# A change to a kernel

A Trainium2 kernel in Tile. Each change is traced through the code before it is run; then its result is given, and at the end why.

## The inputs

From the reference program:

~~~python
D_MODEL = 1024
BATCH = 1
SEQ = 256
DEPTH = 2
CHUNK = 64
Q_BLOCK = 128
D_FF = 2816
NORM_EPS = 1e-6
A_HEADS = 4
A_QK_DIM = 64
A_V_DIM = 2 * A_QK_DIM
A_WIDTH = A_HEADS * A_V_DIM
A_COLS = 3 * A_WIDTH
B_HEAD_DIM = 64
B_WIDTH = D_MODEL - A_WIDTH
B_HEADS = B_WIDTH // B_HEAD_DIM
B_DECAY_RANK = 64
B_A_RANK = 64
B_GATE_RANK = 128
B_VRES_RANK = 32
B_LN_EPS = 64e-5
B_COLS = 3 * B_WIDTH + B_DECAY_RANK + B_A_RANK + B_GATE_RANK
B_SPLITS = [B_WIDTH, 2 * B_WIDTH, 3 * B_WIDTH, 3 * B_WIDTH + B_DECAY_RANK,
            3 * B_WIDTH + B_DECAY_RANK + B_A_RANK]
EVEN_IN = A_COLS + B_COLS
C_HEADS = 4
C_QK_DIM = D_MODEL // C_HEADS
C_V_DIM = 2 * C_QK_DIM
C_QK_WIDTH = C_HEADS * C_QK_DIM
C_V_WIDTH = C_HEADS * C_V_DIM
ODD_IN = 2 * C_QK_WIDTH + 2 * C_V_WIDTH
N_EVEN = (DEPTH + 1) // 2
N_ODD = DEPTH // 2
kernel_name = 'hybrid_diffattn_rwkv7_retention_macaron'
~~~

The reference program's inputs, by name, type and shape:

~~~text
x: float32 [1, 256, 1024]
norms: float32 [2, 6, 1024]
ffn_wgu: float32 [2, 2, 1024, 5632]
ffn_wd: float32 [2, 2, 2816, 1024]
even_w_in: float32 [1, 1024, 3328]
even_w_out: float32 [1, 1024, 1024]
diff_lam: float32 [1, 4, 64]
diff_subln: float32 [1, 128]
rwkv_mu: float32 [1, 1792]
rwkv_vec: float32 [1, 7, 512]
rwkv_w_up: float32 [1, 64, 512]
rwkv_a_up: float32 [1, 64, 512]
rwkv_g_up: float32 [1, 128, 512]
rwkv_v0: float32 [0, 512]
rwkv_v_down: float32 [0, 512, 32]
rwkv_v_up: float32 [0, 32, 512]
odd_w_in: float32 [1, 1024, 6144]
odd_w_out: float32 [1, 2048, 1024]
~~~

## The kernel

This version passes the check below. Parts that the changes do not touch are left out, as marked.

~~~python
import math
from contextlib import ExitStack
import numpy as np
import concourse.bass as bass
import concourse.tile as tile
from concourse import mybir
F32 = mybir.dt.float32
F32R = mybir.dt.float32r
BF16 = mybir.dt.bfloat16
AF = mybir.ActivationFunctionType
ALU = mybir.AluOpType
AX = mybir.AxisListType
PSUM = bass.MemoryType.PSUM
P = 128
# ... lines 15 to 18 left out
EPS = 1e-6
# ... lines 20 to 24 left out
NRAW0, FIRST = 12, 56
CONSTANTS = 40
# ... lines 27 to 42 stand in the diff
    at, n = {}, 0
    for name, w in spec:
        at[name] = (n, n + w)
        n += w
    return at, n
C0, C0_N = _columns([("ident", 128)])
# ... lines 49 to 54 left out
PR, PR_N = _columns(
# ... lines 56 to 86 left out
def _layout(inputs):
    a = {n: np.asarray(v) for n, v in inputs.items()}
    f = np.float32
    def cols(w, k_tiles=4):
        k, n = w.shape
        return w.reshape(-1, k_tiles, P, n).transpose(0, 2, 1, 3).reshape(-1, P, k_tiles * n)
    def ffn(l, j, i):
# ... lines 94 to 98 left out
        dn = cols(a["ffn_wd"][l, j], 2)
        out = []
        for c in range(NCH):
            out += [gu[c, 0], gu[c, 1]]
            if c:
                out.append(dn[c - 1])
        return out + [dn[NCH - 1]]
    def even():
        w, out = a["even_w_in"][0], []
        b0 = 1536
        at = {"k": b0 + 512, "r": b0, "v": b0 + 1024, "q2": 0, "k2": 512, "v2": 1024}
        for c in EVEN_ORDER:
            if c == "low":
                out += list(cols(w[:, b0 + 1536 :], 8))
            elif c in ("q2", "k2"):
# ... lines 114 to 120 stand in the diff
        def ch(c):
            return list(cols(w[:, c : c + 512]))
        def head(c):
            return list(cols(w[:, c : c + 256], 8))
        for h in range(4):
            out += ch(2048 + h * 512) + ch(4096 + h * 512)
            if h:
                out += wo[2 * h - 2 : 2 * h]
# ... lines 129 to 131 left out
        return out + wo[6:8]
    units = []
    for i, (kind, l, j) in enumerate(PLAN):
        units += ffn(l, j, i) if kind == "ffn" else even() if kind == "even" else odd()
# ... lines 136 to 145 left out
    s, _ = PR["mu_s"]
# ... lines 147 to 152 left out
    s, _ = PR["r_k"]
# ... lines 154 to 175 left out
class Trunk:
# ... lines 177 to 185 left out
        self.even_cm = tc.tile_pool(name="even", bufs=1)
        self.even_p = self.even_cm.__enter__()
        self.first_cm = tc.tile_pool(name="first", bufs=NRAW0)
        self.first_p = self.first_cm.__enter__()
        c0 = self.sb.tile([P, P + PR_N], F32, name="c0")
        self.ident, self.par = c0[:, :P], c0[:, P:]
# ... lines 192 to 202 left out
        self.pos = [0, 0]
# ... lines 204 to 210 left out
    def hx(self, b):
        return self.sb.tile([P, 512], F32R, tag=f"hx{b}", name="hx", bufs=2)
    def small(self, n, name, bufs=4):
        return self.sb.tile([P, n], F32, tag=name, name=name, bufs=bufs)
    def ps(self, tag, name="ps"):
        return self.ps_p.tile([P, 512], F32, tag=tag, name=name)
    def tp(self, name="tp"):
        return self.ps("tp", name)
# ... lines 219 to 226 left out
    def pump(self):
        nc = self.nc
        at = min(self.pos)
        lim = min(2 * self.n_units, 2 * at + (NW if at > 5 else 6))
        while self.n_split < lim:
            while self.n_dma < min(2 * self.n_units, self.n_split + (NRAW0 if self.n_dma < FIRST else NRAW)):
                i = self.n_dma
                for b, q in self.ahead.pop(i, ()):
                    c = slice(q * 512, q * 512 + 512)
                    nc.sync.dma_start(out=self.x[b][:, c], in_=self.io["x"][b * P : (b + 1) * P, c])
                r = (self.first_p if i < FIRST else self.raw_p).tile([P, 1024], F32, tag="raw", name="raw")
# ... lines 238 to 245 left out
            r = self.raws.pop(i)
            h = self.w_p.tile([P, 1024], F32R, tag="wh", name="wh")
            l = self.w_p.tile([P, 1024], F32R, tag="wl", name="wl")
            n = 512 if i < SPLIT else 1024
            for c in range(0, 1024, n):
                c = slice(c, c + n)
                nc.scalar.copy(out=h[:, c], in_=r[:, c])
# ... lines 253 to 259 stand in the diff
        k0 = 0 if first else 8 - n
        mm = self.nc.tensor.matmul
        for i in range(n):
            h, l = w[2 * i // n]
            c = slice(i % (n // 2) * width, (i % (n // 2) + 1) * width)
            kt = k0 + i
# ... lines 266 to 271 stand in the diff
        mm = self.nc.tensor.matmul
        for n in range(2):
            for t in range(2):
                wh, wl = w[t]
                c = slice(n * 512, n * 512 + 512)
# ... lines 277 to 283 stand in the diff
            o = ps[:, t * 256 : t * 256 + 256]
            for kt in range(8):
                h, l = w[kt // 4]
                c = slice(kt % 4 * 256 + t * P, kt % 4 * 256 + t * P + P)
# ... lines 288 to 293 stand in the diff
        mm = self.nc.tensor.matmul
        for kt in range(8):
            h, l = w[kt // 4]
            c = slice(kt % 4 * 256 + t * P, kt % 4 * 256 + t * P + P)
            both = self.xp[:, kt].rearrange("p a b t -> p (a b t)")
            mm(ps, lhsT=h[:, c], rhs=both, start=kt == 0, stop=False)
            mm(ps[:, :256], lhsT=l[:, c], rhs=both[:, :256], start=False, stop=kt == 7)
        return ps
    def joined(self, u, out):
        for t in range(2):
            ps = self.proj_parts(u, t)
# ... lines 305 to 316 stand in the diff
            nc.vector.tensor_tensor(out=hl, in0=tp[:, :256], in1=hh.bitcast(F32), op=ALU.subtract)
        else:
            nc.scalar.mul(out=hh, in_=tp[:, :256], mul=g)
            nc.vector.scalar_tensor_tensor(
                out=hl, in0=tp[:, :256], scalar=g, in1=hh.bitcast(F32), op0=ALU.mult, op1=ALU.subtract
            )
        return [v.rearrange("p (a t) -> p a t", a=2) for v in (hh, hl)]
    def power(self, v, eps, n=1, name="rs"):
        s = self.small(n, "pw_in")
        r = self.small(n, name, bufs=6)
# ... lines 327 to 343 left out
    def pre_(self, b, gi):
        nc, x = self.nc, self.x[b]
        xh, xl = self.xh[:, :, b], self.xl[:, :, b]
        for q in range(2):
            tp = self.tp()
            for i in range(4):
                kt = q * 4 + i
                nc.tensor.transpose(tp[:, i * P : (i + 1) * P], x[:, kt * P : (kt + 1) * P], self.ident)
            for i in range(4):
                kt = q * 4 + i
# ... lines 354 to 368 left out
        tp = self.tp()[:, :P]
        self.nc.tensor.matmul(tp, lhsT=rw, rhs=self.ident, start=True, stop=True)
        self.nc.scalar.copy(out=self.rsb[:, b], in_=tp)
# ... lines 372 to 377 left out
    def post(self, b, acc, gi, half, rs=None):
        with self.tc.high_priority(LIFT_POST):
            self.post_(b, acc, gi, half, rs)
    def post_(self, b, acc, gi, half, rs):
# ... lines 382 to 394 left out
        rs = self.power2(ss, EPS * s * s, "rsp")
# ... lines 396 to 400 left out
    def ffn(self, b, u, l, j):
# ... lines 402 to 405 left out
        xT, rs = self.pre(b, gi), None
        acc = None
        hT, h = {}, {}
        def turn(c):
            hT[c] = self.turn(b, h.pop(c).rearrange("p (a t) -> p a t", a=2))
        for c in range(NCH + 1):
            if c == 3:
                self.gpost(gi)
            if c < NCH and not c0 <= c < c1:
# ... lines 415 to 417 left out
                if rs is None:
                    rs = self.rstd(b)
# ... lines 420 to 434 left out
            elif c < NCH:
                if b == 0:
                    while 1 not in J:
                        yield "wait"
# ... lines 439 to 463 left out
            if acc is None:
                acc = [self.ps(f"ac{b}") for _ in range(2)]
# ... lines 466 to 478 left out
    def odd(self, b, u, l, j):
        nc, mx, S = self.nc, self.mix, self.shared
        gi = l * 3 + 1
        xT, rs = self.pre(b, gi), None
# ... lines 483 to 489 left out
        acc = None
        ms, hT = {}, {}
        def chunk():
# ... lines 493 to 496 left out
            if rs is None:
                rs = self.rstd(b)
# ... lines 499 to 502 left out
        def value(h, ps):
# ... lines 504 to 524 left out
        def turn(h, i):
            hT[h, i] = self.turn(b, ms[h].rearrange("p (a t) -> p a t", t=P)[:, 2 * i : 2 * i + 2])
        def out(h):
            nonlocal u, acc
            if acc is None:
                acc = [self.ps(f"ac{b}") for _ in range(2)]
# ... lines 531 to 538 left out
        for ps in chunk():
# ... lines 540 to 545 left out
        for ps in chunk():
            yield
        gate(0, ps)
        for c in range(2):
            for n in "qk":
                for h in (2 * c, 2 * c + 1):
                    if b == 0:
                        while "in1" not in S:
                            yield "wait"
# ... lines 555 to 590 left out
    def even(self, b, u, l, j):
        nc, mx, io = self.nc, self.mix, self.io
        gi = l * 3 + 1
        xT, rs = self.pre(b, gi), None
        self.gpost(gi)
        S = self.shared
# ... lines 597 to 609 left out
        def last_cols(parts):
            at = 0
            while at < len(parts):
# ... lines 613 to 616 left out
                at = to
        def shifted(parts, name):
            zm = T2("zm", 516).rearrange("p (a t) -> p a t", a=4)
            if b:
                first = S[f"last_{name}"]
            else:
                last = S[f"last_{name}"] = mx.tile([P, 4], F32, name=f"last_{name}")
                if name == "s":
                    V.memset(last, 0.0)
            n = len(parts)
            if b:
                V.tensor_copy(out=zm[:, :n, 0], in_=first[:, :n])
            else:
                V.memset(zm[:, :n, 0], 0.0)
            for src, mu, omu, dst, i in parts:
                r = src.shape[0]
                nc.scalar.mul(out=zm[:r, i, 1:], in_=src, mul=mu)
                V.scalar_tensor_tensor(
                    out=dst, in0=src, scalar=omu, in1=zm[:r, i, :P], op0=ALU.mult, op1=ALU.add
                )
            if not b:
                for r, c in last_cols(parts):
                    V.tensor_copy(out=last[:r, c], in_=zm[:r, c, P])
# ... lines 640 to 647 stand in the diff
                    for i in range(4)
# ... lines 649 to 661 stand in the diff
            nc.tensor.transpose(tp[:, 2 * P : 3 * P], z[:, 128:256], self.ident)
            low = T2("low")[:, : 3 * P].rearrange("p (a t) -> p a t", a=3)
            shifted(
                [
                    (tp[:64, 0:P], self.col("mu_s", 0, 64), om[:64, 8:9], low[:64, 0], 0),
                    (tp[:64, P : 2 * P], self.col("mu_s", 1, 64), om[:64, 9:10], low[:64, 1], 1),
                    (tp[:, 2 * P : 3 * P], self.col("mu_s", 2), om[:, 10:11], low[:, 2], 2),
# ... lines 669 to 671 left out
            nc.scalar.activation(out=low[:64, 0], in_=low[:64, 0], func=AF.Tanh)
            V.memset(low[64:65, 0:2], 1.0)
# ... lines 674 to 691 stand in the diff
            self.row(mu, R_MUV, 512)
# ... lines 693 to 698 left out
            v = mx.tile([P, 512], F32, tag=f"rv{b}", name="rv")
# ... lines 700 to 703 left out
        def keys(i, ps):
            rsb = self.rsb.rearrange("p b t -> p (b t)")[:, None, :].to_broadcast([P, 2, 256])
            V.tensor_tensor(
                out=kT[:, 2 * i : 2 * i + 2], in0=ps.rearrange("p (a t) -> p a t", a=2), in1=rsb, op=ALU.mult
            )
        def queries(i, ps):
            if i == 0:
                for n in range(2):
                    S[f"qT{n}"] = self.hx(n).bitcast(F32).rearrange("p (a t) -> p a t", a=4)
            p = ps.rearrange("p (a b t) -> p a b t", a=2, b=2)
            for h in (2 * i, 2 * i + 1):
                for n in range(2):
                    nc.scalar.mul(out=S[f"qT{n}"][:, h], in_=p[:, h % 2, n], mul=0.125 * 4.0 ** (h + 1))
        def values(ps):
# ... lines 718 to 788 stand in the diff
            yield
# ... lines 790 to 796 left out
    def even_setup(self):
        nc, mx, S = self.nc, self.mix, self.shared
        V = nc.vector
        S.update(self.constants)
        om = mx.tile([P, 20], F32, name="om")
        for name, at, n in (("mu_k", 0, 4), ("mu_r", 4, 4), ("mu_s", 8, 3)):
            s = PR[name][0]
            V.tensor_scalar(
                out=om[:, at : at + n], in0=self.par[:, s : s + n], scalar1=-1.0, scalar2=1.0, op0=ALU.mult, op1=ALU.add
# ... lines 806 to 825 left out
        nl = mx.tile([P, 1], F32, name="nl")
# ... lines 827 to 830 left out
    def attention(self, b, qT, kT, rs):
        nc, mx, S = self.nc, self.mix, self.shared
        V, A, mm = nc.vector, nc.scalar, nc.tensor.matmul
        n, H = (b + 1) * P, 4 >> b
        d0 = CE["dist"][0] + 256 - n
        dist = S["ce"][:, None, d0 : d0 + n].to_broadcast([P, H, n])
        nsl = CE["nsl"][0]
        ss = self.small(4, "ss4", 2)
# ... lines 839 to 844 stand in the diff
                    r = slice(m * 64, m * 64 + 64)
                    mm(sp[m][:, i], lhsT=qT[r, h, :], rhs=kT[r, h, :n], start=True, stop=True)
            s = mx.tile([P, 2, H, n], F32, tag="s", name="s")
            for m in range(2):
                V.scalar_tensor_tensor(
                    out=s[:, m], in0=sp[m], scalar=rs[:, 0:1], in1=dist, op0=ALU.mult, op1=ALU.add
                )
            mxv = self.small(8, "mx", 2)[:, : 2 * H].rearrange("p (m h) -> p m h", m=2)
            V.tensor_reduce(out=mxv, in_=s, axis=AX.X, op=ALU.max)
            slopes = S["ce"][:, None, nsl + h0 : nsl + h0 + H].to_broadcast([P, 2, H])
            V.tensor_tensor(out=mxv, in0=mxv, in1=slopes, op=ALU.mult)
            sm = self.small(8, "sm", 2)[:, : 2 * H].rearrange("p (m h) -> p m h", m=2)
            for m in range(2):
                for i, h in enumerate(heads):
                    A.activation(
# ... lines 860 to 862 left out
            ri = self.small(8, "ri", 2)[:, : 2 * H].rearrange("p (m h) -> p m h", m=2)
            V.reciprocal(out=ri, in_=sm)
            V.tensor_tensor(out=ri[:, 1], in0=ri[:, 1], in1=S["nl"].to_broadcast([P, H]), op=ALU.mult)
            for i in range(H):
                A.mul(out=s[:, 1, i], in_=s[:, 1, i], mul=ri[:, 1, i : i + 1])
                V.scalar_tensor_tensor(
# ... lines 869 to 877 stand in the diff
                    c = (i * (b + 1) + k) * P
# ... lines 879 to 884 stand in the diff
                    mm(
                        op[:, i * P : (i + 1) * P], lhsT=pT[:, i, k], rhs=S[f"av{k}"][:, h * P : (h + 1) * P],
                        start=k == 0, stop=k == b,
                    )
# ... lines 889 to 900 stand in the diff
        ce = lambda name: S["ce"][:, CE[name][0] : CE[name][1]]
        om = S["om"]
        ar = mx.tile([P, 4, 2, P], F32, tag=f"ar{b}", name="ar")
        be = mx.tile([P, 4, P], F32, tag=f"be{b}", name="be")
        ka = mx.tile([P, 4, P], F32, tag=f"ka{b}", name="ka")
# ... lines 906 to 913 stand in the diff
                mm(pc[:, i], lhsT=th[:, t * P : (t + 1) * P], rhs=ce("ucum"), start=True, stop=True)
            w = mx.tile([P, 2, 2, P + 1], F32, tag="w", name="w")
            wx, wi = w[:, 0], w[:, 1]
            A.activation(out=wx, in_=pc, func=AF.Exp, scale=-KW)
            A.activation(out=wi, in_=pc, func=AF.Exp, scale=KW)
            kk = self.t2("kk")[:, : 2 * P].rearrange("p (a t) -> p a t", a=2)
            for i in range(2):
                t = 2 * g + i
                A.mul(out=kk[:, i], in_=fk[:, t], mul=self.col("k_k", t))
            V.scalar_tensor_tensor(out=be[:, T], in0=ta[:, T], scalar=1.0, in1=kk, op0=ALU.add, op1=ALU.mult)
            V.tensor_tensor(out=be[:, T], in0=be[:, T], in1=wi[:, :, 1:], op=ALU.mult)
            V.tensor_tensor(out=ar[:, T, 0], in0=kk, in1=wx[:, :, :P], op=ALU.mult)
            for i in range(2):
                t = 2 * g + i
                A.activation(
                    out=ta[:, t], in_=ta[:, t], func=AF.Identity, scale=om[:, 11 + t : 12 + t],
                    bias=om[:, 15 + t : 16 + t],
                )
            V.tensor_tensor(out=ta[:, T], in0=ta[:, T], in1=fk[:, T], op=ALU.mult)
            V.tensor_tensor(out=ka[:, T], in0=ta[:, T], in1=wi[:, :, 1:], op=ALU.mult)
            V.tensor_tensor(out=ar[:, T, 1], in0=fr[:, T], in1=wx[:, :, 1:], op=ALU.mult)
            nc.gpsimd.tensor_tensor(out=fr[:, T], in0=fr[:, T], in1=ta[:, T], op=ALU.mult)
# ... lines 936 to 941 stand in the diff
                mm(pn[:, 0, i], lhsT=kk[:, i], rhs=S["ce"][:, t : t + 2 * WIDE], start=True, stop=True)
                mm(pn[:, 1, i], lhsT=fr[:, 2 * g + i], rhs=self.par[:, s : s + 2 * WIDE], start=True, stop=True)
            n4 = lambda v: v.rearrange("p (i c) -> p i c", i=2)
            n = nd[:, 4 * g : 4 * g + 4]
# ... lines 946 to 951 stand in the diff
        V, G, A, mm = nc.vector, nc.gpsimd, nc.scalar, nc.tensor.matmul
        ce = lambda name: S["ce"][:, CE[name][0] : CE[name][1]]
        ac = lambda name: self.ps(f"ac{1 - b}", name)
        if b == 0:
            work = mx.tile([P, 4, 8, 64], F32, tag="work", name="work")
            nt, xy, XP, nf = (work[:, i] for i in range(4))
        else:
            nt, xy, XP, nf, s0 = (mx.tile([P, 8, 64], F32, tag=t, name="work") for t in ("th", "ta", "fk", "fr", "w"))
        h8 = lambda ap: ap.rearrange("p (h c) -> p h c", c=64)
        h32 = lambda ap: ap.rearrange("p (h c) -> p h c", c=32)
        pair = lambda name, n: [ac(name)[:, : 4 * n].rearrange("p (h c) -> p h c", h=4) for _ in range(2)]
        m32 = lambda name: ce(name)[:, None, :].to_broadcast([P, 8, 32])
        bc = lambda ap: ap[:, :, None].to_broadcast([ap.shape[0], ap.shape[1], 64])
        lo, hi = slice(0, 64), slice(64, 128)
        halves = (lo, hi)
        Q = [slice(32 * q, 32 * q + 32) for q in range(4)]
        vh = lambda h: S[f"v{b}"][:, h * 64 : h * 64 + 64]
        heads = [(h, halves[h % 2], h // 2) for h in range(8)]
        ar, be, ka, ends, nd, bon = F
        xy = xy.rearrange("p h c -> p (h c)")
        xx, yy = h32(xy[:, :256]), h32(xy[:, 256:])
        pp = XP[:, :, :32]
        Y = mx.tile([P, 8, P], F32, name=f"inv{b}")
# ... lines 975 to 977 left out
        G.memset(XP[Q[0], :, 32:], 0.0)
        pl = pair("pl", 64)
        for h, r, i in heads:
            for c in halves:
# ... lines 982 to 988 stand in the diff
                mm(px[Q[q], h], lhsT=nt[Q[q], h, Q[q % 2]], rhs=self.ident[Q[q], Q[q]], start=True, stop=True)
# ... lines 990 to 1009 stand in the diff
                mm(p1[Q[q + 1], h], lhsT=nt[Q[q], h, 32:], rhs=xx[Q[q], h], start=True, stop=True)
# ... lines 1011 to 1016 stand in the diff
                mm(p2[Q[q], h], lhsT=pp[Q[q + 1], h], rhs=yy[Q[q + 1], h], start=True, stop=True)
        for h in range(8):
            mm(po[Q[1], h], lhsT=yy[Q[1], h], rhs=pp[Q[1], h], start=True, stop=True)
        G.tensor_copy(out=XP[Q[1], :, 32:], in_=xx[Q[1]])
        A.copy(out=XP[Q[1], :, :32], in_=po[Q[1]])
        A.copy(out=Y[Q[0], :, Q[1]], in_=p2[Q[0]])
# ... lines 1023 to 1043 stand in the diff
            return t
        p = pair("pm", P)
# ... lines 1046 to 1054 stand in the diff
                yield
            sc = self.small(4, "sc", 2)
# ... lines 1057 to 1062 stand in the diff
            mm(pr[:, h], lhsT=mt[h % 2][:, i], rhs=vh(h), start=True, stop=not b)
# ... lines 1064 to 1092 stand in the diff
            p = pair("pk", P)
            for n, src in enumerate((ka, be)):
# ... lines 1095 to 1100 stand in the diff
                mm(o, lhsT=gt[h % 2][:, i - 2 * g], rhs=vh(h), start=True, stop=False)
                if b:
# ... lines 1103 to 1109 stand in the diff
        G.tensor_tensor(out=bv, in0=h8(S[f"v{b}"]), in1=bc(bon), op=ALU.mult)
        G.tensor_tensor(out=bv, in0=bv, in1=h8(lb), op=ALU.add)
        mean = self.small(8, "mean", 2)
        V.tensor_reduce(out=mean, in_=yc, axis=AX.X, op=ALU.add)
        V.tensor_scalar(out=mean, in0=mean, scalar1=1.0 / 64, scalar2=None, op0=ALU.mult)
        V.tensor_tensor(out=yc, in0=yc, in1=bc(mean), op=ALU.subtract)
        A.activation(out=sq, in_=yc, func=AF.Square, scale=0.125)
# ... lines 1117 to 1119 left out
        V.tensor_tensor(out=yc, in0=yc, in1=bc(r8), op=ALU.mult)
        V.tensor_tensor(out=yc, in0=yc, in1=h8(lw), op=ALU.mult)
        V.tensor_tensor(out=yc, in0=yc, in1=bv, op=ALU.add)
# ... lines 1123 to 1130 stand in the diff
            yield from getattr(self, kind)(b, u, l, j)
            u += SIZES[kind]
# ... lines 1133 to 1151 stand in the diff
            bounds[n] = s[0]
            n += SIZES[s[0]]
        ends = {n: None}
        for at in bounds:
            if at:
                ends[at] = None
# ... lines 1158 to 1165 stand in the diff
            if done[b] or waits[b]:
                return False
            if b == 1:
                return pos[1] < pos[0] or done[0]
            ahead = pos[0] - pos[1]
            if pos[0] in ends and pos[0] not in after_even and ahead:
# ... lines 1172 to 1190 stand in the diff
                    if self.first_p is not None:
                        self.first_cm.__exit__(None, None, None)
                        self.first_p = None
# ... lines 1194 to 1207 stand in the diff
                        self.even_cm.__exit__(None, None, None)
                        self.even_p = None
            except StopIteration:
                done[b] = True
# ... lines 1212 to 1215 left out
def kernel(**inputs):
    import concourse.bacc as _bacc
    from concourse.bass_utils import run_bass_kernel_spmd as _run
    arrays = {f"in_{n}_dram": v for n, v in _layout(inputs).items()}
    nc = _bacc.Bacc("TRN2", target_bir_lowering=False, num_devices=1)
    io = {
        n[3:-5]: nc.dram_tensor(n, v.shape, mybir.dt.from_np(v.dtype), kind="ExternalInput").ap()
        for n, v in arrays.items()
# ... lines 1224 to 1229 left out
~~~

## The check

Each version is built for the chip and then run in the instruction-level simulator with its race detector on. The run must end, and the outputs must be finite and agree with the reference within bounds. A version can fail by a data race, a semaphore race, a deadlock, NaN or inf, wrong values, a read of memory that it has not written, or a refusal by the build. The simulator fills memory that was never written with NaN and refuses most reads of bytes that still belong to an earlier tile. Tile gives a tile its slot at its first write; tiles of one tag take their slots in the order in which the code first writes them, while other ready work may be reordered; a deadlock over slots is found when the kernel is built.

## Change 1, to the kernel above

~~~diff
--- before.py
+++ after.py
@@ -27,16 +27,13 @@
 LAG = 3
 LAG0 = (6, 12)
 WIDE = 16
-LAGS = {"even": (7, 10, 2)}
 LIFT_PRE, LIFT_POST = 300, 100
 X = (0, 1, 2)
 SPLIT = 6
 JOINT = {None: (2, 11), 0: (1, 11)}
-LIFT = (200, 600, 600)
-RATE = (1, 1, 1.15)
-LANES = (2, 1, 0)
+LIFT = 600
 U_FFN, U_EVEN, U_ODD = 3 * NCH, 17, 32
-EVEN_ORDER = ("k", "r", "low", "q2", "k2", "v", "v2")
+EVEN_ORDER = ("k", "r", "low", "v", "q2", "k2", "v2")
 PLAN = [("ffn", 0, 0), ("even", 0, 0), ("ffn", 0, 1), ("ffn", 1, 0), ("odd", 1, 0), ("ffn", 1, 1)]
 SIZES = {"ffn": U_FFN, "even": U_EVEN, "odd": U_ODD}
 def _columns(spec):
@@ -114,7 +111,8 @@
                 out += [cols(w[:, i : i + 256], 8)[0] for i in (at[c], at[c] + 256)]
             else:
                 out += list(cols(w[:, at[c] : at[c] + 512]))
-        return out + list(cols(a["even_w_out"][0], 2))
+        wo = list(cols(a["even_w_out"][0], 2))
+        return out + wo[2:] + wo[:2]
     def odd():
         w, out = a["odd_w_in"][0], []
         wo = list(cols(a["odd_w_out"][0], 2))
@@ -253,7 +251,10 @@
                 nc.vector.tensor_tensor(out=l[:, c], in0=r[:, c], in1=h[:, c].bitcast(F32), op=ALU.subtract)
             self.split.setdefault(i // 2, []).append((h, l))
             self.n_split += 1
-    def proj(self, ps, u, first, last, xT, width=512):
+    def proj(self, *a):
+        for _ in self.proj_slices(*a):
+            pass
+    def proj_slices(self, ps, u, first, last, xT, width=512):
         w = self.split[u]
         xh, xl = xT
         n = 2048 // width
@@ -266,6 +267,8 @@
             mm(ps[:, :width], lhsT=xh[:, kt, :], rhs=h[:, c], start=first and i == 0, stop=False)
             mm(ps[:, :width], lhsT=xh[:, kt, :], rhs=l[:, c], start=False, stop=False)
             mm(ps[:, :width], lhsT=xl[:, kt, :], rhs=h[:, c], start=False, stop=last and i == n - 1)
+            if i == n // 2 - 1:
+                yield "slice", 1.4
     def outp(self, acc, u, hT, first, last):
         w = self.split[u]
         hh, hl = hT
@@ -277,7 +280,7 @@
                 mm(acc[n], lhsT=hh[:, t], rhs=wh[:, c], start=first and t == 0, stop=False)
                 mm(acc[n], lhsT=hh[:, t], rhs=wl[:, c], start=False, stop=False)
                 mm(acc[n], lhsT=hl[:, t], rhs=wh[:, c], start=False, stop=last and t == 1)
-    def proj_features(self, ps, u):
+    def features_slices(self, ps, u):
         w, xh, xl = self.split[u], self.xh, self.xl
         mm = self.nc.tensor.matmul
         for t in range(2):
@@ -288,6 +291,8 @@
                 mm(o, lhsT=h[:, c], rhs=xh[:, kt], start=kt == 0, stop=False)
                 mm(o, lhsT=h[:, c], rhs=xl[:, kt], start=False, stop=False)
                 mm(o, lhsT=l[:, c], rhs=xh[:, kt], start=False, stop=kt == 7)
+                if kt == 3 or (kt == 7 and not t):
+                    yield "slice", 1.4
     def proj_parts(self, u, t):
         ps = self.ps("mm")
         w = self.split[u]
@@ -305,12 +310,12 @@
             o = out[:, t * 256 : t * 256 + 256]
             self.nc.scalar.copy(out=o, in_=ps[:, 256:])
             self.nc.vector.tensor_tensor(out=o, in0=ps[:, :256], in1=o, op=ALU.add)
-    def turn(self, b, src, g=None):
+    def turn(self, b, src, g=None, into=None):
         nc = self.nc
         tp = self.tp()
         for t in range(2):
             nc.tensor.transpose(tp[:, t * P : (t + 1) * P], src[:, t], self.ident)
-        t = self.hx(b)
+        t = self.hx(b) if into is None else into
         hh, hl = t[:, :256], t[:, 256:]
         if g is None:
             nc.scalar.copy(out=hh, in_=tp[:, :256])
@@ -640,8 +645,10 @@
         om = S["om"]
         def feature(ps, name, mu, om_at):
             z = scaled(ps, T2("z"))
+            yield 0, 1.3
+            yield from self.room(2.6)
             tp = transposes(z, 4)
-            d = mx.tile([P, 4, P], F32, tag=f"f{name}", name=f"f{name}")
+            d = mx.tile([P, 4, P], F32, tag=f"av{'kr'.index(name)}" if b else f"f{name}", name=f"f{name}")
             shifted(
                 [
                     (tp[:, i * P : (i + 1) * P], self.col(mu, i), om[:, om_at + i : om_at + i + 1], d[:, i], i)
@@ -649,13 +656,16 @@
                 ],
                 name,
             )
-            return d
+            done[name] = d
+            yield 0.45, 0
         ups = S["ups"]
         kT = S["akT"]
         done = {}
         def low_rank(ps):
             z = T2("z")
             scaled(ps[:, :256], z[:, :256])
+            yield 0, 1.1
+            yield from self.room(2.2)
             tp = self.tp()
             nc.tensor.transpose(tp[:64, 0:P], z[:, 0:64], self.ident)
             nc.tensor.transpose(tp[:64, P : 2 * P], z[:, 64:128], self.ident)
@@ -674,18 +684,29 @@
             sxg = mx.tile([P, P], F32, tag=f"sxg{b}", name="sxg")
             nc.scalar.activation(out=sxg, in_=low[:, 2], func=AF.Tanh, scale=0.5)
             V.tensor_scalar(out=sxg, in0=sxg, scalar1=0.5, scalar2=0.5, op0=ALU.mult, op1=ALU.add)
+            yield 0.35, 3.2
+            while b and "formed0" not in S:
+                yield
+            yield from self.room(1.5)
             pw = self.tp("pw")
             mm(pw, lhsT=low[:65, 0], rhs=ups[:65, 0], start=True, stop=True)
             th = mx.tile([P, 512], F32, tag="th", name="th")
             nc.scalar.activation(out=th, in_=pw, func=AF.Tanh, scale=0.5)
             V.tensor_scalar(out=th, in0=th, scalar1=1.0, scalar2=None, op0=ALU.add)
+            yield 0.9, 0
+            yield from self.room(1.5)
             pa = self.tp("pa")
             for t in range(4):
                 mm(pa[:, t * P : (t + 1) * P], lhsT=ups[:65, 1, t * P : (t + 1) * P], rhs=low[:65, 1], start=True, stop=True)
             ta = mx.tile([P, 4, P], F32, tag="ta", name="ta")
             nc.scalar.activation(out=ta.rearrange("p a b -> p (a b)"), in_=pa, func=AF.Tanh, scale=0.5)
-            F = self.rwkv_features(b, done["k"], done["r"], th, ta)
-            S[f"core{b}"] = self.spawn(2 * b, self.rwkv(b, F, sxg))
+            yield 0.9, 0
+            while "k" not in done or "r" not in done:
+                yield
+            yield 0, 1.8
+            F = yield from self.rwkv_features(b, done["k"], done["r"], th, ta)
+            S[f"formed{b}"] = True
+            yield from self.rwkv(b, F, sxg)
         def value(ps):
             z = scaled(ps, T2("z"))
             zs, mu = T2("zs"), T2("mu")
@@ -718,71 +739,61 @@
             av = mx.tile([P, 512], F32, tag=f"av{b}", name="av")
             scaled(ps, av)
             S[f"av{b}"] = av
-        steps = {
+        jobs = {
             "k": lambda ps: feature(ps, "k", "mu_k", 0),
             "r": lambda ps: feature(ps, "r", "mu_r", 4),
-            "low": low_rank, "v": value, "v2": values,
+            "low": low_rank,
         }
-        left = None
         for c in EVEN_ORDER:
             if c in ("q2", "k2"):
                 for i in range(2):
                     if b == 0:
-                        while "in1" not in S:
-                            yield "wait"
                         ps = self.ps("mm")
-                        self.proj_features(ps, u)
+                        yield from self.features_slices(ps, u)
                         (queries if c == "q2" else keys)(i, ps)
+                        self.stream_took = 1.4
+                    else:
+                        self.stream_took = 0
                     u += 1
-                    if left:
-                        left()
-                        left = None
-                    if i:
-                        done[c] = True
-                        if "k2" in done and "q2" in done:
-                            done["att"] = self.spawn(1, self.attention(b, S[f"qT{b}"], kT, rs))
+                    if i and c == "k2":
+                        att = self.spawn(1 + 3 * b, self.attention(b, S[f"qT{b}"], kT, rs), 1.5)
                     yield
                 continue
             ps = self.ps("mm")
             if c != "low":
-                self.proj(ps, u, True, False, xT)
+                yield from self.proj_slices(ps, u, True, False, xT)
+                self.stream_took = 1.4
                 u += 1
-                if left:
-                    left()
                 if rs is None:
                     rs = self.rstd(b)
                 yield
-                self.proj(ps, u, False, True, xT)
-                if f"in{b}" not in S:
+                yield from self.proj_slices(ps, u, False, True, xT)
+                if c == EVEN_ORDER[0]:
                     self.spread(b, rs)
-                    S[f"in{b}"] = True
             else:
-                self.proj(ps, u, True, True, xT, 256)
-                if left:
-                    left()
+                yield from self.proj_slices(ps, u, True, True, xT, 256)
+            self.stream_took = 1.4
             u += 1
-            def left(c=c, ps=ps):
-                done[c] = steps[c](ps)
-            if c == "low" or c == EVEN_ORDER[-1]:
-                left()
-                left = None
+            if c in jobs:
+                job = self.spawn(2 * b, jobs[c](ps))
+                if c == "low":
+                    core = S[f"core{b}"] = job
+            else:
+                with self.tc.high_priority(LIFT):
+                    (value if c == "v" else values)(ps)
             if c == EVEN_ORDER[-1]:
                 S[f"through{b}"] = True
             yield
-        att, core = done["att"], S[f"core{b}"]
         def free():
             return S["core0"]["done"] if b else "through1" in S
         acc = None
-        for i, job in enumerate((att, att, core, core)):
-            while not job["done"] or (acc is None and not free()):
+        for i, job in enumerate((core, core, att, att)):
+            while not job["done"] or self.now < job["at"] or (acc is None and not free()):
                 yield "wait"
-            if i == 2:
-                mr = S[f"mr{b}"]
-                rest = [self.turn(b, mr[:, 2 * k : 2 * k + 2]) for k in range(2)]
-            hT = S.pop(f"att{b}{i}") if i < 2 else rest[i - 2]
             if acc is None:
                 acc = [self.ps(("mm", "ac1")[b]) for _ in range(2)]
-            self.outp(acc, u, hT, i == 0, i == 3)
+            self.outp(acc, u, S.pop(f"{'att' if i > 1 else 'mr'}{b}{i % 2}"), i == 0, i == 3)
+            self.stream_took = 2.8
             u += 1
             if i == 3:
                 self.post(b, acc, gi, False)
@@ -839,6 +850,7 @@
         ma = self.hx(b).bitcast(F32).rearrange("p (a t) -> p a t", a=4)
         for h0 in range(0, 4, H):
             heads = range(h0, h0 + H)
+            yield from self.room(4.5, 2)
             sp = [self.tp("sp").rearrange("p (h k) -> p h k", h=H) for _ in range(2)]
             for i, h in enumerate(heads):
                 for m in range(2):
@@ -869,9 +881,10 @@
                     out=s[:, 0, i], in0=s[:, 0, i], scalar=ri[:, 0, i : i + 1], in1=s[:, 1, i],
                     op0=ALU.mult, op1=ALU.add,
                 )
-            yield
+            yield 1.7, 8.0
             while f"av{b}" not in S:
                 yield
+            yield from self.room(1.6)
             tp = self.tp()
             for i in range(H):
                 for k in range(b + 1):
@@ -879,6 +892,8 @@
                     nc.tensor.transpose(tp[:, c : c + P], s[:, 0, i, k * P : (k + 1) * P], self.ident)
             pT = mx.tile([P, H, b + 1, P], F32, tag="pT", name="pT")
             A.copy(out=pT.rearrange("p h k t -> p (h k t)"), in_=tp)
+            yield 0.45, 1.3
+            yield from self.room(3.0)
             op = self.tp("op")[:, : H * P]
             for i, h in enumerate(heads):
                 for k in range(b + 1):
@@ -889,12 +904,15 @@
             A.copy(out=ma[:, h0 : h0 + H].rearrange("p h c -> p (h c)"), in_=op)
             for i, h in enumerate(heads):
                 self.sumsq(op[:, i * P : (i + 1) * P], P ** -0.5, ss[:, h : h + 1])
-            yield
+            yield 0.9, 0
         r4 = self.power(ss, EPS, 4, "r4")
         V.tensor_tensor(out=ma, in0=ma, in1=r4[:, :, None].to_broadcast([P, 4, P]), op=ALU.mult)
-        yield
+        yield 0, 5.0
         for i in range(2):
+            yield from self.room(1.6)
             S[f"att{b}{i}"] = self.turn(b, ma[:, 2 * i : 2 * i + 2], S["sub"])
+            yield 0.25, 0
+        yield 0, 1.6
     def rwkv_features(self, b, fk, fr, th, ta):
         nc, mx, S = self.nc, self.mix, self.shared
         V, mm, A = nc.vector, nc.tensor.matmul, nc.scalar
@@ -906,8 +924,10 @@
         ends = mx.tile([P, 2, 4], F32, tag=f"ends{b}", name="ends")
         nd = mx.tile([P, 8], F32, tag=f"nd{b}", name="nd")
         bon = mx.tile([P, 8], F32, tag=f"bon{b}", name="bon")
+        kks = []
         for g in range(2):
             T = slice(2 * g, 2 * g + 2)
+            yield from self.room(1.6)
             pc = self.tp("pc")[:, : 2 * (P + 1)].rearrange("p (a t) -> p a t", a=2)
             for i in range(2):
                 t = 2 * g + i
@@ -936,6 +956,11 @@
             V.tensor_copy(out=ends[:, 0, T], in_=wi[:, :, 0])
             V.tensor_copy(out=ends[:, 1, T], in_=wx[:, :, P])
             A.activation(out=kk, in_=kk, func=AF.Square)
+            kks.append(kk)
+            yield 0.45, 0.3
+        yield 0, 4.5
+        for g, kk in enumerate(kks):
+            yield from self.room(1.2)
             pn = self.tp("pn")[:, : 8 * WIDE].rearrange("p (n i c) -> p n i c", n=2, i=2)
             for i in range(2):
                 t, s = CE["ind"][0], PR["r_k"][0] + 2 * (2 * g + i)
@@ -946,6 +971,7 @@
             V.tensor_scalar(out=n4(n), in0=pn[:, 0, :, :2], scalar1=1e-24, scalar2=-2.0, op0=ALU.max, op1=ALU.mult)
             V.reciprocal(out=n, in_=n)
             V.tensor_copy(out=n4(bon[:, 4 * g : 4 * g + 4]), in_=pn[:, 1, :, :2])
+            yield 0.9, 0
         return ar, be, ka, ends, nd, bon
     def rwkv(self, b, F, sxg):
         nc, mx, S = self.nc, self.mix, self.shared
@@ -982,7 +1008,7 @@
                 mm(pl[h % 2][c, i], lhsT=be[r, i, c], rhs=ar[r, i, 0, c], start=True, stop=True)
         for q in range(2):
             V.tensor_tensor(out=nt[:, q::2], in0=pl[q], in1=bc(nd[:, q::2]), op=ALU.mult)
-        yield
+        yield 0.8, 1.6
         px = h32(ac("px")[:, :256])
         for h in range(8):
             for q in range(4):
@@ -990,20 +1016,21 @@
         V.tensor_tensor(out=xx, in0=px, in1=m32("m1"), op=ALU.mult)
         V.tensor_tensor(out=xx, in0=xx, in1=m32("eye"), op=ALU.add)
         V.transpose(out=yy, in_=xx)
-        yield
+        yield 0.7, 1.9
         for b2 in (2, 4, 8, 16):
             p1 = h32(ac("p1")[:, :256])
             for h in range(8):
                 for q in range(4):
                     mm(p1[Q[q], h], lhsT=nt[Q[q], h, Q[q % 2]], rhs=xx[Q[q], h], start=True, stop=True)
             V.tensor_tensor(out=pp, in0=p1, in1=m32(f"m{b2}"), op=ALU.mult)
+            yield 0.66, 0.9
             p2 = h32(ac("p2")[:, :256])
             for h in range(8):
                 for q in range(4):
                     mm(p2[Q[q], h], lhsT=pp[Q[q], h], rhs=yy[Q[q], h], start=True, stop=True)
             V.tensor_tensor(out=yy, in0=p2, in1=yy, op=ALU.add)
             V.transpose(out=xx, in_=yy)
-            yield
+            yield 0.66, 1.5
         p1 = h32(ac("p1")[:, :256])
         for h in range(8):
             for q in (0, 2):
@@ -1011,6 +1038,7 @@
         A.copy(out=pp[Q[1]], in_=p1[Q[1]])
         V.tensor_copy(out=pp[Q[3]], in_=p1[Q[3]])
         G.tensor_copy(out=XP[Q[0], :, :32], in_=xx[Q[0]])
+        yield 0.3, 0.9
         p2, po = h32(ac("p2")[:, :256]), h32(ac("p2")[:, :256])
         for h in range(8):
             for q in (0, 2):
@@ -1023,21 +1051,23 @@
         V.tensor_copy(out=Y[Q[2], :, Q[3]], in_=p2[Q[2]])
         for q in (2, 3, 0, 1):
             G.tensor_copy(out=Y[Q[q], :, Q[q]], in_=yy[Q[q]])
+        yield 0.6, 0.3
         po = pair("po", 64)
         for h, r, i in heads:
             mm(po[h % 2][lo, i], lhsT=be[r, i, lo], rhs=ar[r, i, 0, hi], start=True, stop=True)
         for q in range(2):
             V.tensor_tensor(out=nf[lo, q::2], in0=po[q][lo], in1=bc(nd[lo, q::2]), op=ALU.mult)
-        yield
+        yield 0.8, 1.6
         p1 = h8(ac("p1"))
         for h in range(8):
             mm(p1[hi, h], lhsT=nf[lo, h], rhs=XP[lo, h], start=True, stop=True)
         A.copy(out=XP[hi], in_=p1[hi])
+        yield 0.9, 1.2
         p2 = h8(ac("p2"))
         for h in range(8):
             mm(p2[lo, h], lhsT=XP[hi, h], rhs=Y[hi, h, hi], start=True, stop=True)
         V.tensor_copy(out=Y[lo, :, hi], in_=p2[lo])
-        yield
+        yield 0.9, 0
         def masked(p, mask):
             t = mx.tile([P, 4, P], F32, tag=f"gram{b}", name="gram", bufs=2)
             V.tensor_tensor(out=t, in0=p, in1=mask[:, None, :].to_broadcast([P, 4, P]), op=ALU.mult)
@@ -1046,9 +1076,20 @@
         for h, r, i in heads:
             mm(p[h % 2][:, i], lhsT=ka[r, i], rhs=ar[r, i, 0], start=True, stop=True)
         mt = [masked(q, ce("mk")[:, :P]) for q in p]
-        yield
+        yield 1.7, 0 if b else 1.0
+        if not b:
+            bt = []
+            for src, t in ((be, nf), (ka, XP)):
+                pt = ac("pt")
+                for i in range(4):
+                    nc.tensor.transpose(pt[:, i * P : i * P + P], src[:, i], self.ident)
+                t = t.rearrange("p h c -> p (h c)")
+                A.copy(out=t, in_=pt)
+                bt.append(t.rearrange("p (a c) -> p a c", a=4))
+            yield 0.9, 0.5
         while f"v{b}" not in S:
             yield
+        yield 0, 1.0
         if b:
             G.memset(s0, 0.0)
             while "st" not in S:
@@ -1057,6 +1098,7 @@
             V.tensor_tensor(out=sc, in0=S["ends0"][:, 1], in1=ends[:, 0], op=ALU.mult)
             for q, r in enumerate(halves):
                 V.tensor_tensor(out=s0[r, q::2], in0=S["st"][r], in1=bc(sc[r]), op=ALU.mult)
+            yield 0, 1.8
         R, Z = nt, xy.rearrange("p (h c) -> p h c", c=64)
         pr = h8(ac("pr"))
         for h, _, i in heads:
@@ -1064,29 +1106,21 @@
             if b:
                 mm(pr[:, h], lhsT=ar[:, i, 0], rhs=s0[:, h], start=False, stop=True)
         A.copy(out=R, in_=pr)
-        yield
+        yield 1.8 * (b + 1), 1.3
         pz = h8(ac("pz"))
         for h, _, _ in heads:
             mm(pz[:, h], lhsT=Y[:, h], rhs=R[:, h], start=True, stop=True)
         V.tensor_tensor(out=Z, in0=pz, in1=bc(nd), op=ALU.mult)
-        yield
+        yield 1.8, 1.4
         if not b:
             st = mx.tile([P, 4, 64], F32, tag="st", name="st")
-            bt = []
-            for src in (be, ka):
-                pt = ac("pt")
-                for i in range(4):
-                    nc.tensor.transpose(pt[:, i * P : i * P + P], src[:, i], self.ident)
-                t = mx.tile([P, 4, P], F32, tag=f"gram{b}", name="bt", bufs=2)
-                A.copy(out=t.rearrange("p a b -> p (a b)"), in_=pt)
-                bt.append(t)
             pst = h8(ac("pst")[:, :256])
             for h, r, i in heads:
                 mm(pst[r, i], lhsT=bt[0][:, i, r], rhs=Z[:, h], start=True, stop=False)
                 mm(pst[r, i], lhsT=bt[1][:, i, r], rhs=vh(h), start=False, stop=True)
             A.copy(out=st, in_=pst)
             S["st"], S["ends0"] = st, ends
-            yield
+            yield 1.9, 0
         yc, bv, sq = nt, XP, nf
         groups = (slice(0, 4), slice(4, 8))
         for g, T in enumerate(groups):
@@ -1095,6 +1129,7 @@
                 for h, r, i in heads[T]:
                     mm(p[h % 2][:, 2 * n + i - 2 * g], lhsT=src[r, i], rhs=ar[r, i, 1], start=True, stop=True)
             gt = [masked(q, ce("mk")[:, 1:]) for q in p]
+            yield 1.8, 1.9
             py = h8(ac("py")[:, :256])
             for h, _, i in heads[T]:
                 o = py[:, h - 4 * g]
@@ -1103,7 +1138,7 @@
                     mm(o, lhsT=ar[:, i, 1], rhs=s0[:, h], start=False, stop=False)
                 mm(o, lhsT=gt[h % 2][:, 2 + i - 2 * g], rhs=Z[:, h], start=False, stop=True)
             A.copy(out=yc[:, T], in_=py)
-            yield
+            yield 1.8 + 0.9 * b, 0
         lw, lb = self.t2("lnw"), self.t2("lnb")
         self.row(lw, R_LNW, 512)
         self.row(lb, R_LNB, 512)
@@ -1123,8 +1158,14 @@
         pg = ac("pg")
         mm(pg, lhsT=sxg, rhs=S["ups"][:, 2], start=True, stop=True)
         V.tensor_tensor(out=yc, in0=h8(pg), in1=yc, op=ALU.mult)
-        S[f"mr{b}"] = yc.rearrange("p (a h) c -> p a (h c)", a=4)
-        yield
+        mr = yc.rearrange("p (a h) c -> p a (h c)", a=4)
+        yield 0.9, 8.5
+        for i in range(2):
+            yield from self.room(1.6)
+            t = mx.tile([P, 512], F32R, tag=f"gram{b}", name="mr", bufs=2)
+            S[f"mr{b}{i}"] = self.turn(b, mr[:, 2 * i : 2 * i + 2], None, t)
+            yield 0.25, 0
+        yield 0, 1.6
     def block(self, b):
         u = 0
         for kind, l, j in self.plan:
@@ -1133,19 +1174,31 @@
         for q, e in enumerate((self.nc.sync, self.nc.scalar)):
             c = slice(q * 512, q * 512 + 512)
             e.dma_start(out=self.out[b * P : (b + 1) * P, c], in_=self.x[b][:, c])
-    def spawn(self, lane, gen):
-        job = {"gen": gen, "done": False}
-        self.lanes[lane].append(job)
+    def spawn(self, rank, gen, lag=0.0):
+        job = {"gen": gen, "rank": rank, "at": self.now + self.stream_took + lag, "done": False}
+        self.jobs.append(job)
         return job
-    def step_lanes(self):
-        for i in LANES:
-            lane = self.lanes[i]
-            self.credit[i] = min(self.credit[i] + RATE[i], 4.0) if lane else 0.0
-            while lane and self.credit[i] >= 1:
-                self.credit[i] -= 1
-                with self.tc.high_priority(LIFT[i]):
-                    if next(lane[0]["gen"], "end") == "end":
-                        lane.pop(0)["done"] = True
+    def room(self, hold, n=1):
+        while sorted(self.tp_free)[n - 1] > self.now:
+            yield
+        for _ in range(n):
+            self.tp_free = [self.tp_free[1], self.now + hold]
+    def step_jobs(self):
+        for job in sorted(self.jobs, key=lambda j: j["rank"]):
+            if job["at"] > self.now:
+                continue
+            with self.tc.high_priority(LIFT):
+                said = next(job["gen"], "end")
+            if said is None:
+                continue
+            if said == "end":
+                job["done"] = True
+                self.jobs.remove(job)
+            else:
+                self.now += said[0]
+                job["at"] = self.now + said[1]
+            return True
+        return False
     def run(self):
         bounds, n = {}, 0
         for s in self.plan:
@@ -1158,8 +1211,7 @@
         starts = list(bounds)
         n_u = n
         gens, done, pos = [self.block(0), self.block(1)], [False, False], self.pos
-        self.lanes = [[], [], []]
-        self.credit = [0.0] * 3
+        self.jobs, self.now, self.tp_free, self.stream_took, order_cm = [], 0.0, [0.0, 0.0], 0.0, None
         waits = [False, False]
         after_even = {at + SIZES["even"] for at, kind in bounds.items() if kind == "even"}
         def ready(b):
@@ -1172,19 +1224,27 @@
                 return False
             lag = LAG
             for at, kind in bounds.items():
-                if kind in LAGS and LAGS[kind][0] <= pos[0] - at < LAGS[kind][1]:
-                    lag = LAGS[kind][2]
-                elif at == 0 and kind == "ffn" and pos[0] < LAG0[1]:
+                if at == 0 and kind == "ffn" and pos[0] < LAG0[1]:
                     lag = 1 + pos[0] // LAG0[0]
             return ahead < lag
+        sizes = {"low": 1, "out": 2}
+        turns, at = [], next(at for at, kind in bounds.items() if kind == "even")
+        for c in EVEN_ORDER + ("out", "out"):
+            n = sizes.get(c, 2)
+            turns += [0, 1] * 2 if c in ("q2", "k2") else [0] * n + [1] * n
         while not all(done):
             self.pump()
-            order = (0, 1) if ready(0) else (1,) if ready(1) else ()
-            if not order:
-                waits = [False, False]
+            even = at <= pos[1] < at + SIZES["even"] and pos[0] >= at and (pos[0] > at or order_cm is not None)
+            if even and self.step_jobs():
+                continue
+            if even:
+                b = turns[pos[0] + pos[1] - 2 * at]
+            else:
                 order = (0, 1) if ready(0) else (1,) if ready(1) else ()
-                self.step_lanes()
-            b = order[0]
+                if not order:
+                    waits = [False, False]
+                    order = (0, 1) if ready(0) else (1,) if ready(1) else ()
+                b = order[0]
             if pos[b] in bounds:
                 kind = bounds[pos[b]]
                 if kind != "ffn" and self.mix is None:
@@ -1194,14 +1254,27 @@
                     self.mix_cm = self.tc.tile_pool(name=f"mix_{kind}", bufs=1)
                     self.mix = self.mix_cm.__enter__()
                     self.shared = {}
+                    if kind == "even":
+                        order_cm = self.tc.manual_schedule(engines={mybir.EngineType.PE})
+                        order_cm.__enter__()
             try:
-                if next(gens[b]) == "wait":
-                    waits[b] = True
+                said = next(gens[b])
+                if said == "wait":
+                    if even:
+                        self.now = max(self.now + 0.1, min((j["at"] for j in self.jobs), default=0.0))
+                    else:
+                        waits[b] = True
                     continue
+                if said is not None:
+                    self.now += said[1]
+                    continue
+                self.now += self.stream_took
                 pos[b] += 1
                 waits = [False, False]
-                self.step_lanes()
                 if self.mix is not None and b == 1 and bounds.get(pos[1], "ffn") == "ffn" and pos[1] in ends:
+                    if order_cm is not None:
+                        order_cm.__exit__(None, None, None)
+                        order_cm = None
                     self.mix_cm.__exit__(None, None, None)
                     self.mix = None
                     if self.even_p is not None:
~~~

### Trace

1. The diff in order.
 - Constants: `LAGS`, `RATE`, `LANES` go, `LIFT` becomes 600, and `EVEN_ORDER` puts "v" before "q2".
 - `_layout`: the even output weights become `wo[2:] + wo[:2]`.
 - `proj_slices` and `features_slices` become generators that yield `"slice", 1.4`.
 - `turn` gains `into`.
 - `feature`, `low_rank`: now jobs with yields and `room`. Block 1's fk/fr move to tags `av0`/`av1`.
 - `even`: jobs are spawned per block, and attention gets rank `1 + 3 * b`. Output order is core, core, att, att.
 - `attention`: `room` calls and timed yields around the `tp` PSUM tiles and tags `s`, `pT`.
 - `rwkv_features`: both `kk` tiles live until a second loop.
 - `rwkv`: timed yields; `bt` moves from tag `gram0` into `nf` and `XP`; `mr` halves go to tag `gram{b}`.
 - `run`: lanes become a rank-sorted job list, with a fixed `turns` list and `manual_schedule` on PE.

2. Weight order. `cols(..., 2)` gives four units of 256 rows; units 0 and 1 are attention rows, 2 and 3 are core rows. The new list is core, core, att, att. The consumer pops `'att' if i > 1 else 'mr'` with `i % 2`: mr0, mr1, att0, att1. The two agree.

3. Do the turns match the unit count? k 4, r 4, low 2, v 4, q2 4, k2 4, v2 4, out 4+4 give 34 = 2 × `U_EVEN` (17). On entry `pos[0] == at` and `order_cm` is None, so the ordinary order picks block 0, which opens the pool and sets `order_cm`. Later passes use `turns[0] = 0`. Closed.

4. Is a bank of `mm` stranded by a job? `spawn` sets `at = now + stream_took`, then `self.now += self.stream_took` reaches the same value. `step_jobs` then runs the first step, which evacuates ps, before the next stream slice. Closed.

5. `last_k`, `last_r` and `last_s` are written by block 0's `shifted`, read by block 1's. k0 is spawned two units ahead of k1, and low0 one unit ahead of low1 with a better rank, so the entry is in `S` first.

6. Tags `av0`/`av1`. The tile av of block 0 takes the slot of block 1's fk, which is released after `rwkv_features(1)`. Block 1's low job waits for `formed0`, with about 18 units of lag in the two chains. The stream has v, q2, k2 and v2 before `values(0)`: 11.2 + 22.4 + 5.6, about 39. The features therefore come first by a good margin.

7. `bt` in `nf` and `XP`. The last earlier reads are the `p1` and `p2` matmuls, emitted before; `bv` and `sq` write after `pst` has read. Shapes are 512 floats on each side. `gram{b}` with bufs=2 runs mt, gt, gt, mr; each pair's readers are emitted before the next pair is written. Sound.

8. Two `kk` tiles live. If `kk` has one slot (its line is left out), the second one's write waits for `pn` of g=0. That follows `pc` of g=1 on PE, and `pc` is evacuated by `A.activation(out=wx...)` without `kk`. No cycle in either case.

9. Attention jobs. Before, both blocks went through `self.spawn(1, ...)`, one lane, stepping only `lane[0]`, so attention 1 began after attention 0 ended. Now they are separate jobs of ranks 1 and 4. Can attention 1 start in the middle of attention 0, and what do they share?
 - Tag `s`: `mx.tile([P, 2, H, n], F32, tag="s", name="s")` in `mix_even` with `bufs=1`; one slot of 2·4·128·4 = 4096 bytes (2·2·256·4 for block 1).
 - Tag `tp`: two slots. `tp_free` has two entries, and `pair` takes two of each `ac` tag, as `acc` takes two of `mm`: 8 banks in four pairs.
 - `sp` takes both `tp` slots and gives them back when `V.scalar_tensor_tensor(out=s[:, m], in0=sp[m], ...)` has read them.

10. The clock by hand. Let block 0's last k2 unit end at time n. Its spawn has `lag` 1.5, so attention 0 has `at` = n+1.5. The next turn is block 1's k2 unit, which sets `stream_took = 0` and spawns attention 1 with at = n+1.5. The stream then runs v2 of block 0: slices end at n+1.4 and n+2.8.
 At T = n+2.8 attention 0 has the better rank. `room(4.5, 2)` passes, it emits `sp` and `s`, and both `tp_free` entries become T+4.5. It says `yield 1.7, 8.0`: now = T+1.7, next step not before T+9.7.
 Attention 1 is tried next; `room` needs both entries ≤ now, so it says None until T+4.5. The stream does two more slices, T+3.1 and T+4.5, and `values(0)` puts av0 in `S`.
 At about T+4.5, `room` lets attention 1 through, 5.2 before attention 0 may go on. It emits its two `sp` tiles, then `s`. Nothing at the head of `attention` waits for the other block.

11. What that order means for slots. Block 1's `s` gets its slot at its first write, the `scalar_tensor_tensor` reading `sp[0]`. That slot belongs to block 0's `s`, whose last readers are `nc.tensor.transpose(tp[:, c : c + P], s[:, 0, i, ...])`, emitted at T+9.7 or later. Those transposes write a new `tp` tile, which in code order comes after block 1's two `sp`.
 Both `tp` slots are held by block 1's `sp` until their readers run, and those wait for the `s` slot. The cycle is: `sp` of block 1 → slot `s` → transposes of block 0 → slot `tp` → `sp` of block 1. PE is in manual order here as well, so the transposes stay behind the score matmuls.

12. Could other jobs hold attention 1 back past T+9.7? Rank 0 (core 0) and rank 2 (block 1's core job) run first and advance `now`. Their yields carry lags such as `0.66, 0.9` and `1.8, 1.3`; when neither is ready, rank 4 is tried. One or the other would need to be ready each time, or block 1's low job would need to keep `tp_free` occupied, for about 5 units. That is possible in the heavy steps, since two 1.8 steps cover each other's 1.3 lag. It is not the likely course, and the stream itself advances only when attention 1 has had its chance. `room` is only a time model: it checks `tp_free`, not the `s` slot.

13. The output part. `acc` of block 0 takes `mm` after `through1`, and that of block 1 takes `ac1` after core 0 is done. `hx{b}` has two slots for qT, ma and two turned halves; each old tile's last read precedes its successor's write. Nothing further.

14. Weighing. No unordered access or unwritten read was found; Tile orders all the moved ones. Space does not grow, since fk/fr of block 1 reuse equal tags. The finding is the cycle of step 11: two attention jobs interleaved over the single `s` slot and the two `tp` slots. It depends on the emission order in step 10, which the printed numbers favour. The forecast is a deadlock over slots, found when the kernel is built.

Verdict before the run: it deadlocks (chance of passing: 22 in 100).

### Result

The version deadlocked.

~~~text
DeadlockException: Deadlock detected!
Tile wh_3880 (needed by I-3882, InstTensorCopy from kernel.py::250) is waiting for a slot of tag 'wh' (without tag= or offset=, a tile's tag is its name) of pool 'wsp' (bufs=8); all of that tag's slots are held by wh_2652, wh_2658, wh_2842, wh_2848, wh_3224, wh_3230, wh_3528, wh_3534.
Tile raw_3884 (needed by I-3885, InstDMACopy from kernel.py::237) is waiting for a slot of tag 'raw' (without tag= or offset=, a tile's tag is its name) of pool 'raw' (bufs=3); all of that tag's slots are held by raw_3526, raw_3532, raw_3878.
Tile s_3621 (needed by I-3622, InstTensorScalarPtr from kernel.py::861) is waiting for a slot of tag 's' (without tag= or offset=, a tile's tag is its name) of pool 'mix_even' (bufs=1); all of that tag's slots are held by s_3456.
Tile tp_3785 (needed by I-3786, InstMatmult from kernel.py::892) is waiting for a slot of tag 'tp' (without tag= or offset=, a tile's tag is its name) of pool 'ps' (bufs=2); all of that tag's slots are held by sp_3615, sp_3616.
If the tiles on a line above must be live at the same time, raise bufs= for their tag or give some of them another tag.
  line 1299, in kernel: with tile.TileContext(nc) as tc:
~~~

## Trying a fix

Steps 10 and 11 found this fault. `s_3621` is block 1's, `s_3456` block 0's; `tp_3785` is block 0's transpose tile, kept out by `sp_3615` and `sp_3616`. The `wh` and `raw` lines are likely followers. Attention 1 must wait until attention 0 has emitted its loop, which protects `pT` too.

~~~diff
--- before.py
+++ after.py
@@ -851,4 +851,6 @@
         for h0 in range(0, 4, H):
             heads = range(h0, h0 + H)
+            while b and "mixed0" not in S:
+                yield
             yield from self.room(4.5, 2)
             sp = [self.tp("sp").rearrange("p (h k) -> p h k", h=H) for _ in range(2)]
@@ -906,4 +908,5 @@
                 self.sumsq(op[:, i * P : (i + 1) * P], P ** -0.5, ss[:, h : h + 1])
             yield 0.9, 0
+        S[f"mixed{b}"] = True
         r4 = self.power(ss, EPS, 4, "r4")
         V.tensor_tensor(out=ma, in0=ma, in1=r4[:, :, None].to_broadcast([P, 4, P]), op=ALU.mult)
~~~

Every reader of block 0's `s` and `pT` is now emitted before block 1 writes either tag, so block 1's `sp` tiles no longer stand ahead of block 0's transposes. Attention 0 needs nothing from attention 1, and a bare `yield` lets the stream go on, so the wait ends. No tile is added. The risk is a later fault hidden by this one, in the output part or in a tag whose line is left out. A pass is the likelier result. Chance of passing: 77 in 100.

The patched version passed the check.

The run confirms that the wait on `mixed0` removes the deadlock and that no later fault in the check was hidden behind it; the patched version was not run on a chip. The patch cures the fault, but the two attention loops are no longer interleaved in the order of emission; attention 1 may still start before attention 0 has ended. "Must wait until attention 0 has emitted its loop" is too strong: by the code, a flag set after block 0's transposes would break the cycle over `s`, though no such version was run. The guard of `pT` was not tested alone.

## Why change 1 failed

The deciding rule comes from the code and the message: a slot frees only after its tile's last use, here a read, so a job that pauses while it holds the single `s` slot needs a `tp` slot later to release it. `room` tests only `tp_free`. In the passing kernel the same `tag="s"` was safe: both attention jobs shared lane 1, and only `lane[0]` stepped.

On a chip. The build stops while the instructions are being ordered, so no program exists and nothing reaches a chip.

The trace in hindsight. Step 11 decided it: it names the cycle that the message prints. Step 10's clock gave the interleaving; its figures recount right (T+4.5 against T+9.7, 5.2 apart).

Step 12's open doubt, whether other jobs could hold attention 1 back past the transposes, is settled by the message: it was not held back. Step 8 argued both cases of a left-out line, and step 6 rested on an estimated "about 18 units" of lag. The patched version passed with both places unchanged, which shows no fault there but does not establish the estimate. The trace named no second fault, and none showed.

To carry over. When jobs that ran one after another in a lane become separately scheduled, list every tag whose slots both use. Then check whether one can pause holding a slot that the other waits for, while the other holds slots of another tag that the first needs before it can release its own.
